# A change to a kernel

A Trainium2 kernel in raw Bass. Each change is traced through the code before it is run; then its result is given, and at the end why.

## The inputs

From the reference program:

~~~python
D_MODEL = 1024
BATCH = 1
SEQ = 256
DEPTH = 2
CHUNK = 64
N_MIXERS = 2
DA_HEADS = 8
DA_HEAD_DIM = 64
DA_V_DIM = 2 * DA_HEAD_DIM
DA_PROJ = 3 * DA_HEADS * 2 * DA_HEAD_DIM
Q_BLOCK = 128
GLA_HEADS = 4
GLA_KEY_WIDTH = D_MODEL // 2
GLA_VAL_WIDTH = D_MODEL
GLA_DK = GLA_KEY_WIDTH // GLA_HEADS
GLA_DV = GLA_VAL_WIDTH // GLA_HEADS
GLA_PROJ = 2 * GLA_KEY_WIDTH + 2 * GLA_VAL_WIDTH
GLA_GATE_RANK = 16
GLA_TAU = 16.0
FFN_DIM = 2816
N_EXPERTS = 8
TOP_K = 2
EXPERT_DIM = 3584
EXPERT_BLOCK = 256
NORM_EPS = 1e-6
kernel_name = "hybrid_diffattn_gla_moe_adaln_encoder"
_drawn_inputs = setup_inputs
def setup_inputs(seed: int = 0) -> dict:
    key = jax.random.key(seed)
    ks = iter(jax.random.split(key, 40))
    n_a = (DEPTH + 1) // 2
    n_b = DEPTH // 2
    D = D_MODEL
    def nrm(shape, scale):
        return jax.random.normal(next(ks), shape, jnp.float32) * scale
    def gain(shape):
        return 1.0 + nrm(shape, 0.05)
    return {
        "x": nrm((BATCH, SEQ, D), 1.0),
        "c": nrm((BATCH, D), 1.0),
        "ada_w": nrm((DEPTH, D, 6 * D), D ** -0.5),
        "ada_b": nrm((DEPTH, 6 * D), 0.02),
        "norm1_g": gain((DEPTH, D)),
        "norm2_g": gain((DEPTH, D)),
        "da_w_in": nrm((n_a, D, DA_PROJ), D ** -0.5),
        "da_q_gain": gain((n_a, 2, DA_HEAD_DIM)),
        "da_k_gain": gain((n_a, 2, DA_HEAD_DIM)),
        "da_lam_q1": nrm((n_a, DA_HEAD_DIM), 0.1),
        "da_lam_k1": nrm((n_a, DA_HEAD_DIM), 0.1),
        "da_lam_q2": nrm((n_a, DA_HEAD_DIM), 0.1),
        "da_lam_k2": nrm((n_a, DA_HEAD_DIM), 0.1),
        "da_subln_g": gain((n_a, DA_V_DIM)),
        "da_w_out": nrm((n_a, DA_HEADS * DA_V_DIM, D), (DA_HEADS * DA_V_DIM) ** -0.5),
        "gla_w_in": nrm((n_b, D, GLA_PROJ), D ** -0.5),
        "gla_w_a1": nrm((n_b, D, GLA_GATE_RANK), D ** -0.5),
        "gla_w_a2": nrm((n_b, GLA_GATE_RANK, GLA_KEY_WIDTH), GLA_GATE_RANK ** -0.5),
        "gla_b_a": nrm((n_b, GLA_KEY_WIDTH), 0.1),
        "gla_out_g": gain((n_b, GLA_DV)),
        "gla_w_out": nrm((n_b, GLA_VAL_WIDTH, D), GLA_VAL_WIDTH ** -0.5),
        "ffn_w1": nrm((n_a, D, FFN_DIM), D ** -0.5),
        "ffn_w3": nrm((n_a, D, FFN_DIM), D ** -0.5),
        "ffn_w2": nrm((n_a, FFN_DIM, D), FFN_DIM ** -0.5),
        "moe_router": nrm((n_b, D, N_EXPERTS), D ** -0.5),
        "moe_w1": nrm((n_b, N_EXPERTS, D, EXPERT_DIM), D ** -0.5),
        "moe_w3": nrm((n_b, N_EXPERTS, D, EXPERT_DIM), D ** -0.5),
        "moe_w2": nrm((n_b, N_EXPERTS, EXPERT_DIM, D), EXPERT_DIM ** -0.5),
    }
def setup_inputs(seed=0):
    import zlib
    import numpy as np
    out = dict(_drawn_inputs(seed))
    spreads = {}
    factors = {'da_k_gain': 3.006, 'da_lam_q1': 6.995, 'da_lam_k1': 8.0}
    for name, (base, spread) in spreads.items():
        noise = np.random.default_rng([zlib.crc32(name.encode()), seed]).standard_normal(out[name].shape)
        drawn = base * np.exp(spread * noise) if base else spread * noise
        out[name] = __import__('jax').numpy.asarray(drawn.astype(out[name].dtype))
    for name, factor in factors.items():
        out[name] = (out[name] * factor).astype(out[name].dtype)
    return out
~~~

## The kernel

This version passes the check below. Parts that the changes do not touch are left out, as marked.

~~~python
import math
from contextlib import ExitStack
import concourse.bass as bass
from concourse import mybir
ALU = mybir.AluOpType
ACT = mybir.ActivationFunctionType
AX_X = mybir.AxisListType.X
F32 = mybir.dt.float32
F32R = mybir.dt.float32r
I32 = mybir.dt.int32
P = 128
D = 1024
S = 256
TT = S // P
KT = D // P
# ... lines 16 to 27 left out
NE = 8
EF = 3584
FW = 512
# ... lines 31 to 37 left out
SLOT = KT * FW
SUB = 1024
PPC = SLOT // SUB
PIECES = 5
# ... lines 42 to 49 stand in the diff
    for f in range(NCH):
        order += [("w1", f), next(ada), ("w3", f), next(ada)]
        if f:
            order += [("w2", f - 1)]
# ... lines 54 to 61 left out
def stream_of_expert():
    order = []
# ... lines 64 to 68 left out
def build(nc, t):
    order = stream_before_experts()
    index = {key: i for i, key in enumerate(order)}
# ... lines 72 to 83 left out
    FQ = len(fpieces)
# ... lines 85 to 88 left out
    SPREAD_AT = 5
    PT_AT = g_last["w3", 0] + 5
# ... lines 91 to 97 stand in the diff
            return ctx.enter_context(nc.sbuf_tensor(name, shape, dt))
        def sem(name):
            return ctx.enter_context(nc.semaphore(name))
        with ExitStack() as of_mixers:
            def sb_mixer(name, shape):
                return of_mixers.enter_context(nc.sbuf_tensor(name, shape, F32))
# ... lines 104 to 107 left out
            hT = sb_mixer("hT", [P, KT, S])
            halves = sb_mixer("halves", [P, P])
            dist = sb_mixer("dist", [P, S])
# ... lines 111 to 119 left out
        ident = sb("ident", [P, P])
        ones = sb("ones", [P, P])
        tri = sb("tri", [P, P])
        slot_no = sb("slot_no", [P, P])
        NPAR = 8 + 16 + 16 + 96 + 5
        par = sb("par", [P, NPAR])
# ... lines 126 to 132 stand in the diff
        eps = sb("eps", [P, 4])
        gq = sb("gq", [P, 8])
        rstd = sb("rstd", [P, KT, S])
        work = sb("work", [P, 2, 2048])
# ... lines 137 to 141 left out
        posx = sb("posx", [P, 2, TT, NE])
        rt = sb("rt", [P, 9, TT * NE])
        Pm = sb("Pm", [P, TT, P], F32R)
        PmT = sb("PmT", [P, S], F32R)
        with ExitStack() as of_trunk:
            xT = of_trunk.enter_context(nc.sbuf_tensor("xT", [P, KT, S], F32))
            sq = of_trunk.enter_context(nc.sbuf_tensor("sq", [P, KT, S], F32))
# ... lines 149 to 157 stand in the diff
        s_const = sem("s_const")
        s_constv = sem("s_constv")
        s_tp = sem("s_tp")
        s_par = sem("s_par")
        s_cact = sem("s_cact")
# ... lines 163 to 168 stand in the diff
        s_root = sem("s_root")
        s_hp = sem("s_hp")
        s_h = sem("s_h")
        s_fill = sem("s_fill")
        s_evac = sem("s_evac")
# ... lines 174 to 209 left out
        s_st = sem("s_st")
        s_go = sem("s_go")
# ... lines 212 to 217 stand in the diff
        s_ht = sem("s_ht")
        s_hth = sem("s_hth")
        s_htl = sem("s_htl")
# ... lines 221 to 224 left out
        s_lgm = sem("s_lgm")
        s_rexp = sem("s_rexp")
# ... lines 227 to 229 left out
        w_free = sem("w_free")
# ... lines 231 to 247 left out
        s_xt2 = sem("s_xt2")
        s_xa = sem("s_xa")
# ... lines 250 to 254 left out
        s_chain = sem("s_chain")
        s_achain = sem("s_achain")
        s_gchain = sem("s_gchain")
# ... lines 258 to 264 stand in the diff
        wa2 = work[0:GLA_RANK, 1, 1536:2048]
        x_rows = work[:, :, 0:D]
# ... lines 267 to 286 left out
        x_acc = rstd[:, :, :].rearrange("p (t k) s -> p t (k s)", t=TT)
# ... lines 288 to 291 left out
        before, lower_e = work[:, 1, 0:P], work[:, 1, P:P + NE * NE].rearrange("p (e o) -> p e o", e=NE)
# ... lines 293 to 295 left out
        cmp_a = ada_acc[:, 0, 0:128].rearrange("p (t e o) -> p t e o", t=TT, e=NE)
        cmp_b = ada_acc[:, 0, 128:256].rearrange("p (t e o) -> p t e o", t=TT, e=NE)
# ... lines 298 to 303 left out
        def source(key):
            kind, i = key
# ... lines 306 to 319 left out
        def slot_view(i, k, n):
            return ring[:, i % SLOTS, 0:k * n].rearrange("p (k n) -> p k n", k=k)
        def expert_source(e, i):
            what, c, part = eorder[i]
            own = slice(e, e + 1) if isinstance(e, int) else bass.ds(e, 1)
# ... lines 325 to 333 left out
        def raw_tile(q):
            kind, f, j = fpieces[q]
# ... lines 336 to 348 left out
        def wait_landed(eng, i):
            eng.wait_ge(landed[i % SLOTS], 16 * (i // SLOTS + 1))
        block = ctx.enter_context(nc.Block())
        @block.sync
        def _(sp):
            sp.dma_start(x_rows, t["x"][0].rearrange("(t p) d -> p t d", p=P)).then_inc(s_small, 16)
            for r, name in ((88, "da_q_gain"), (89, "da_k_gain")):
                sp.dma_start(row_a[r:r + 1, :], t[name].rearrange("o m d -> o (m d)")).then_inc(s_small, 16)
            sp.dma_start(row_a[90:91, :], t["da_subln_g"]).then_inc(s_small, 16)
            sp.dma_start(row_a[91:93, :], t["gla_out_g"].rearrange("o (k p) -> (o k) p", p=P)).then_inc(s_small, 16)
            for j, name in enumerate(("da_lam_q1", "da_lam_k1", "da_lam_q2", "da_lam_k2")):
# ... lines 360 to 366 stand in the diff
                else:
                    sp.wait_ge(s_fill, 2 * proj_rank[key])
            def load(i, key):
                if i >= SLOTS:
                    wait_used(order[i - SLOTS])
                src, k, n = source(key)
                sp.dma_start(slot_view(i, k, n), src).then_inc(landed[i % SLOTS], 16)
            for i, key in enumerate(order):
                load(i, key)
                if key == ("w1", 1):
                    sp.wait_ge(s_o, H)
# ... lines 378 to 384 stand in the diff
                    if at - SLOTS < PRE:
                        wait_used(order[at - SLOTS])
                    else:
                        sp.wait_ge(slot_left, at - SLOTS - PRE + 1)
                    src, k, n = expert_source(m, i)
                    sp.dma_start(slot_view(at, k, n), src).then_inc(landed[at % SLOTS], 16)
            sp.wait_ge(s_fin, 1)
            for tt in range(TT):
                sp.dma_start(t["out"][0, tt * P:(tt + 1) * P, :], x_acc[:, tt, :]).then_inc(s_out, 16)
            sp.wait_ge(s_out, 16 * TT)
        @block.gpsimd
        def _(pool):
            n = [0]
            def link(ins):
                n[0] += 1
                ins.then_inc(s_gchain, 1)
                pool.wait_ge(s_gchain, n[0])
            nc.gpsimd.memset(ident[:], 0.0).then_inc(s_gchain, 1)
            nc.gpsimd.memset(ones[:], 1.0).then_inc(s_gchain, 1)
# ... lines 404 to 412 left out
            link(nc.gpsimd.iota(dist_i, pattern=[[-1, S]], base=P, channel_multiplier=1))
            link(nc.gpsimd.iota(slot_i, pattern=[[1, S]], base=0, channel_multiplier=0))
# ... lines 415 to 420 stand in the diff
                                    pattern=[[1, P]], channel_multiplier=-1)
            nc.gpsimd.affine_select(out=lower_e, in_=lower_e, compare_op=ALU.is_gt, fill=0.0, base=0,
                                    pattern=[[1, NE], [-1, NE]], channel_multiplier=0).then_inc(s_tables, 1)
            pool.wait_ge(s_xa, 4)
            for m in range(1, NE):
                for n in range(4):
                    tt, half = divmod(n, 2)
                    dst = x_acc[:, tt, half * 512:(half + 1) * 512]
                    pool.wait_ge(s_scb, 4 * (m - 1) + n + 1)
                    nc.gpsimd.tensor_tensor(dst, dst, scattered[:, n % 2, :], ALU.add).then_inc(s_add, 1)
        @block.tensor
        def _(pe):
            mm = nc.tensor.matmul
# ... lines 434 to 437 left out
            nc.tensor.transpose(psum[7][:, 128:176], row_b[0:48, :], ident[0:48, 0:48]).then_inc(s_tp, 1)
            for b in range(4):
                for j in range(2):
                    for i in range(TT):
                        last = nc.tensor.transpose(psum[b][:, j * S + i * P:j * S + (i + 1) * P],
                                                   x_rows[:, i, (2 * b + j) * P:(2 * b + j + 1) * P], ident[:])
# ... lines 444 to 455 stand in the diff
                    pe.wait_ge(s_sq, 8 * n + k + 1)
                    last = mm(psum[6][:, 0:S], ones[:], sq[:, k, :], start=(k == 0), stop=(k == KT - 1))
                if k == KT - 1:
                    last.then_inc(s_ssq, 1)
            def half_project(key, ready, token_major, g):
# ... lines 461 to 465 left out
                if f >= 4:
                    pe.wait_ge(s_evac, f - 3)
# ... lines 468 to 484 left out
            def qk_sums(f):
                pe.wait_ge(s_qsq, f + 1)
                if f >= 2:
# ... lines 488 to 498 stand in the diff
                    qk_sums(2 * (i - 1))
# ... lines 500 to 512 left out
            def turn_map(h):
# ... lines 514 to 519 left out
                nc.tensor.transpose(psum[4][:, 2 * P:3 * P], a["d1"][:, P:S], ident[:]).then_inc(s_pt, 1)
# ... lines 521 to 568 left out
            def ffn_out(f):
                n = ffn_width(f) // P
                for j in range(n):
# ... lines 572 to 587 left out
                    last.then_inc(w_free, 1)
            for f in range(NCH):
# ... lines 590 to 592 left out
                if f:
                    ffn_out(f - 1)
# ... lines 595 to 601 stand in the diff
            last.then_inc(s_a1, 1)
            h2 = (hT, s_h, 16)
# ... lines 604 to 671 left out
            pe.wait_ge(s_evac, 24)
# ... lines 673 to 691 left out
            half_project(("out1", 1), (oT, s_gn, 0), False, 0)
# ... lines 693 to 728 stand in the diff
                            for tt in range(TT):
                                last = mm(psum[bank][:, k * P:(k + 1) * P], h[:, tt, own], Pm[:, tt, :],
                                          start=(tt == 0), stop=(tt == TT - 1))
                    last.then_inc(s_gt, 1)
            def spread(m):
                pe.wait_ge(s_eye, m)
                for n in range(4):
                    tt, half = divmod(n, 2)
                    to, own = PmT[:, tt * P:(tt + 1) * P], slice(half * 512, (half + 1) * 512)
                    mm(psum[2 + n][:, :], to, hg_1[0][:, (m - 1) % 2, own], start=True, stop=False)
                    mm(psum[2 + n][:, :], to, hg_1[1][:, (m - 1) % 2, own], start=False, stop=True).then_inc(s_sct, 1)
# ... lines 740 to 747 left out
            def expert(m):
                for q in range(EQ):
# ... lines 750 to 792 left out
                    last.then_inc(w_free, 1)
# ... lines 794 to 815 left out
                        gather(m + 1)
# ... lines 817 to 823 stand in the diff
            pe.wait_ge(s_ovf, 1)
# ... lines 825 to 832 left out
        def _(act):
            A = nc.scalar.activation
            n_link = [0]
            def link(ins):
                n_link[0] += 1
                ins.then_inc(s_achain, 1)
                act.wait_ge(s_achain, n_link[0])
# ... lines 840 to 844 left out
            rows(row_a, 40, t["ada_b"][0:1].rearrange("l (k p) -> (l k) p", p=P), 48)
# ... lines 846 to 851 stand in the diff
                if n == 0:
                    act.wait_ge(s_constv, 1)
                for k in range(KT):
                    act.wait_ge(s_x, 8 * n + k + 1)
                    A(sq[:, k, :], xT[:, k, :], ACT.Square).then_inc(s_sq, 1)
            tiles_done = [0]
            def split_up_to(q_end):
                while tiles_done[0] <= min(q_end, FQ - 1):
                    q = tiles_done[0]
                    kind, f, j = fpieces[q]
                    wait_landed(act, index[kind, f])
                    act.wait_ge(w_free, q + 1)
                    A(split_tile(w_hi, q), raw_tile(q), ACT.Copy).then_inc(hi_done, 1)
                    tiles_done[0] += 1
# ... lines 866 to 872 stand in the diff
                        A(hg_hi[:, k, :], sq[:, k, :], ACT.Identity, bias=mod[:, l, c + k:c + k + 1]).then_inc(s_nr, 1)
                    else:
                        A(hT[:, k, :], hT[:, k, :], ACT.Identity, bias=mod[:, l, c + k:c + k + 1]).then_inc(s_h, 1)
            def evac(f, dst, func=ACT.Copy):
                act.wait_ge(s_fill, f + 1)
                A(dst, psum[f % 4][:, :], func).then_inc(s_evac, 1)
            def root(dst, src, kind):
                A(dst, src, ACT.Sqrt, bias=eps[:, kind:kind + 1]).then_inc(s_root, 1)
            def load_sqrt_table():
# ... lines 882 to 888 stand in the diff
                    act.wait_ge(s_qn, f - 1)
                root(rstd[:, 2 * (f % 2) + 2:2 * (f % 2) + 4, :], psum[4 + f % 2][:, :], 1)
            for b in range(4):
                act.wait_ge(s_xt, b + 1)
                A(xT[:, 2 * b:2 * b + 2, :], psum[b][:, :], ACT.Copy).then_inc(s_x, 2)
# ... lines 894 to 899 stand in the diff
                if f < 4:
# ... lines 901 to 903 left out
                A(sq[:, 2 * (f % 4):2 * (f % 4) + 2, :], psum[f % 4][:, :], ACT.Square).then_inc(s_qsq, 1)
# ... lines 905 to 1011 left out
            def split_to(Q_end, m_end):
                while tiles_done[0] <= min(Q_end, piece_no(m_end, EQ - 1)):
# ... lines 1014 to 1017 left out
                    act.wait_ge(w_free, Q + 1)
                    A(w_hi[:, Q % PIECES, :], raw_piece(m, q), ACT.Copy).then_inc(hi_done, 1)
                    tiles_done[0] += 1
            act.wait_ge(s_gn, 8)
# ... lines 1022 to 1038 stand in the diff
                for g in range(2):
                    last = A(hg_1[0][:, m % 2, g * 512:(g + 1) * 512], psum[g][:, :], ACT.Copy)
                last.then_inc(s_gh, 1)
            def take_spread(m, n):
# ... lines 1043 to 1045 left out
                A(scattered[:, n % 2, :], psum[2 + n][:, :], ACT.Copy).then_inc(s_scb, 1)
            def high_out(m):
                act.wait_ge(s_yt, m + 1)
                act.wait_ge(s_gge, m + 1)
                for half in range(2):
                    own = slice(half * 512, (half + 1) * 512)
                    last = A(hg_1[0][:, m % 2, own], y_raw[:, own], ACT.Copy, scale=gcol[:, 0:1])
                last.then_inc(s_yh, 1)
            def load_over(e, m, i):
# ... lines 1055 to 1057 left out
                act.dma_start(slot_view(at, k, n), src).then_inc(landed[at % SLOTS], 16)
# ... lines 1059 to 1120 left out
        def _(dve):
            v = nc.vector
            n_link = [0]
            def link(ins):
                n_link[0] += 1
# ... lines 1126 to 1131 stand in the diff
            v.tensor_scalar(gq[:, 0:1], par[:, QG:QG + 1], 1.0, None, ALU.mult)
            v.tensor_scalar(gq[:, 1:2], par[:, QG + 1:QG + 2], math.sqrt(DH), None, ALU.mult)
            v.tensor_scalar(gq[:, 2:3], par[:, QG + 2:QG + 3], (1.0 - LAMBDA_INIT) * math.sqrt(P), None, ALU.mult)
            link(v.tensor_scalar(gq[:, 3:5], par[:, QG + 3:QG + 5], math.sqrt(DV), None, ALU.mult))
# ... lines 1136 to 1141 stand in the diff
            link(v.memset(dist[0:64, 192:256], HIDDEN))
            dve.wait_ge(s_small, 16 * 14)
            v.tensor_tensor(lam_pr[:, 0, :], lam_in[:, 0, :], lam_in[:, 1, :], ALU.mult)
            link(v.tensor_tensor(lam_pr[:, 1, :], lam_in[:, 2, :], lam_in[:, 3, :], ALU.mult))
            v.tensor_reduce(lam[:, 0:2], lam_pr, AX_X, ALU.add).then_inc(s_lam, 1)
            dve.wait_ge(s_lam, 1)
            dve.sem_inc(s_constv, 1)
            dve.wait_ge(s_lame, 1)
# ... lines 1150 to 1164 stand in the diff
                            dve.wait_ge(s_modp, n - 1)
                        v.tensor_scalar(acc, w[:, 0, :], c_act[:, 0:1], None, ALU.mult).then_inc(s_ada, 1)
                    else:
                        dve.wait_ge(s_ada, chunk * (KT - 1) + k)
                        step = v.scalar_tensor_tensor(acc, w[:, k, :], c_act[:, k:k + 1], acc, ALU.mult, ALU.add)
                        if k == KT - 1:
                            step.then_inc(ada_used, 1)
                        else:
                            step.then_inc(s_ada, 1)
                    ada_done[0] += 1
            def mod_third(l, third):
                dve.wait_ge(s_modp, 6 * l + third + 1)
                m = mod[:, l, 8 * third:8 * third + 8]
                for half in range(2):
                    last = v.tensor_reduce(m[:, 4 * half:4 * half + 4],
                                           psum[6 + half][:, :].rearrange("p (j c) -> p j c", j=4), AX_X, ALU.add)
                link(last)
                v.tensor_tensor(m, m, par[:, AB + 48 * l + 8 * third:AB + 48 * l + 8 * third + 8],
# ... lines 1183 to 1198 stand in the diff
                    dve.wait_ge(w_free, PIECES + FQ)
# ... lines 1200 to 1213 stand in the diff
                dve.wait_ge(s_evac, f + 1)
                dst = (bufA if f < 4 else bufB)[:, 2 * (f % 4):2 * (f % 4) + 2, :]
                r = rstd[:, 2 * (f % 2) + 2:2 * (f % 2) + 4, :]
# ... lines 1217 to 1224 left out
            def biased(h):
# ... lines 1226 to 1238 left out
                v.tensor_reduce(nm[:, 2:4], a["t0"], AX_X, ALU.max, negate=True).then_inc(s_mx, 1)
# ... lines 1240 to 1295 left out
            for k in range(KT):
                dve.wait_ge(s_nr, k + 1)
                v.scalar_tensor_tensor(hg_lo[:, k, :], sq[:, k, :], mod[:, 0, 24 + k:25 + k],
                                       hg_hi[:, k, :].bitcast(F32), ALU.add, ALU.subtract).then_inc(s_h, 1)
            for q, (what, f, j) in enumerate(fpieces):
                split_up_to(q + AHEAD)
                if what == "w3":
# ... lines 1303 to 1309 left out
                    v.tensor_tensor(hid_lo[:, f % 2, j // 2, o:o + S], prod_f[:, g % 4, :],
                                    hid_hi[:, f % 2, j // 2, o:o + S].bitcast(F32), ALU.subtract).then_inc(s_hidl, 1)
# ... lines 1312 to 1315 left out
            for m in range(KT):
                if m < 6:
                    dve.wait_ge(s_y, m // 2 + 1)
                else:
                    dve.wait_ge(w_free, PIECES + FQ)
                v.scalar_tensor_tensor(xT[:, m, :], psum[m // 2][:, (m % 2) * S:(m % 2 + 1) * S],
                                       mod[:, 0, 40 + m:41 + m], xT[:, m, :], ALU.mult, ALU.add).then_inc(s_x, 1)
            gains(2)
            invert_root(2)
# ... lines 1325 to 1331 stand in the diff
                v.scalar_tensor_tensor(le[:, tt, :], lz[:, tt, :], -1.0, lz[:, tt, :], ALU.mult, ALU.max).then_inc(s_zb, 1)
            dve.wait_ge(s_ln, 1)
            v.scalar_tensor_tensor(la, lz, 0.0, le, ALU.min, ALU.subtract).then_inc(s_la, 1)
# ... lines 1335 to 1338 left out
            v.tensor_tensor(d16, b16[:, :, CHUNK - 1:CHUNK].to_broadcast([P, GH * NC, CHUNK]), b16,
                            ALU.subtract).then_inc(s_dd, 1)
            dve.wait_ge(s_evac, 20)
# ... lines 1342 to 1366 left out
            for g in range(GH):
# ... lines 1368 to 1372 left out
                dve.wait_ge(s_evac, 25 + g)
# ... lines 1374 to 1381 left out
            r3 = [rt[:, j, :].rearrange("p (t e) -> p t e", t=TT) for j in range(9)]
            sel, tmp, ex, lg = r3[0], r3[3], r3[4], r3[5]
# ... lines 1384 to 1419 stand in the diff
                for tt in range(TT):
                    last = v.tensor_scalar(Pm[:, tt, :], slot_no[:], posx[:, int(m >= NE), tt, own], None, ALU.is_equal)
                last.then_inc(s_P, 1)
            def gates_of(e):
# ... lines 1424 to 1429 stand in the diff
                link(v.tensor_scalar(gate[:, tt, :], ex[:, tt, :], mx[:, 4 + tt:5 + tt], None, ALU.mult))
            gates_of(0)
# ... lines 1432 to 1435 left out
            def overflow_table():
# ... lines 1437 to 1448 left out
                v.tensor_copy(ovi[:, :], rt[:, 5, 0:2 * OVER]).then_inc(s_ovf, 1)
# ... lines 1450 to 1462 left out
            def raw_out(m):
                dve.wait_ge(w_free, PIECES + piece_no(m, EQ))
                for half in range(2):
                    own = slice(half * 512, (half + 1) * 512)
                    last = v.tensor_tensor(y_raw[:, own], psum[2 + half][:, :], g2bc[:, own], ALU.mult)
                last.then_inc(s_yt, 1)
            def low_out(m):
                dve.wait_ge(s_yh, m + 1)
                for half in range(2):
                    own = slice(half * 512, (half + 1) * 512)
# ... lines 1473 to 1475 left out
            def expert(m, over=None):
                m_end = max(m, NE - 1)
                split_to(piece_no(m, AHEAD - 1), m_end)
                for q in range(EQ):
# ... lines 1480 to 1492 left out
                    if q - 1 in TURN_AT:
                        turn = TURN_AT[q - 1]
                        dve.wait_ge(s_hdh, ECH * m + turn + 1)
                        for b in range(parts_of(turn)):
                            own = slice(b * 512, (b + 1) * 512)
# ... lines 1498 to 1511 left out
                if m >= NE - 1:
# ... lines 1513 to 1516 left out
                    for n in range(4):
                        tt, half = divmod(n, 2)
# ... lines 1519 to 1557 left out
~~~

## The check

Each version is built for the chip and then run in the instruction-level simulator with its race detector on. The run must end, and the outputs must be finite and agree with the reference within bounds. A version can fail by a data race, a semaphore race, a deadlock, NaN or inf, wrong values, a read of memory that it has not written, or a refusal by the build. The simulator fills memory that was never written with NaN and refuses most reads of bytes that still belong to an earlier tile. The race detector takes semaphore waits and drains, with what follows from them, as order. Queue order serves between TensorE's matmuls and transposes, except in the row-tile case below; on another engine it does not order a compute instruction's write after an earlier compute instruction's read, whatever the distance. It also counts as data races, when nothing orders them, two engines on one PSUM bank and 32-partition quadrant, reads included; two matmuls from different row tiles of one tiling mode into one bank and quadrant; and two Pool instructions in which different Q7 cores both read or both write the same 16 partitions, the cores being counted from each operand's start partition. A wait on an engine's compute instruction covers its earlier compute instructions. Most reads of SBUF or PSUM bytes last written under another tensor's name are refused, padding included.

## Change 1, to the kernel above

~~~diff
--- before.py
+++ after.py
@@ -42,8 +42,9 @@
 OVER = 3
 AHEAD = PIECES - 1
 def stream_before_experts():
-    ada = iter([("ada0", i) for i in range(12)] + [("ada1", i) for i in range(12)])
-    order = [next(ada) for _ in range(4)]
+    ada = iter([("ada0", i) for i in range(4, 12)] + [("ada1", i) for i in range(12)])
+    by_columns = [("ada0", i) for i in (2, 3, 0, 1)]
+    order = list(by_columns)
     for i in range(6):
         order += [("in0", i), next(ada)]
     order += [("out0", i) for i in range(2)]
@@ -91,7 +92,9 @@
     GAIN_AT = g_last["w3", 1] + 5
     GATHER_AT = g_last["w3", ECH - 1] + 5
     proj_rank = {k: i + 1 for i, k in enumerate([k for k in order if k[0][:-1] in ("in", "out")])}
-    ada_rank = {k: i + 1 for i, k in enumerate([k for k in order if k[0].startswith("ada")])}
+    by_columns = order[0:4]
+    ada_order = [k for k in order if k[0].startswith("ada") and k not in by_columns]
+    ada_rank = {k: i + 1 for i, k in enumerate(ada_order)}
     ROOT = {"norm0": 0, "qk": 1, "sub": 9, "norm1": 13, "norm2": 14, "gla": 15, "norm3": 19}
     with ExitStack() as ctx:
         def sb(name, shape, dt=F32):
@@ -126,7 +129,7 @@
         C0, N1, N2, AB, QG = 0, 8, 24, 40, 136
         c_act = sb("c_act", [P, KT])
         lam = sb("lam", [P, 4])
-        router = sb("router", [P, KT, NE])
+        fold = sb("fold", [P, NE])
         mod = sb("mod", [P, 2, 48])
         ada_acc = sb("ada_acc", [P, 2, 1024])
         cols = sb("cols", [P, 4, KT])
@@ -149,9 +152,14 @@
         h_lo = sb("h_lo", [P, TT, D], F32R)
         h_hi = sb("h_hi", [P, TT, D], F32R)
         SUB_BANKS = (6, 0, 1, 2)
+        ROW_BANKS = (4, 5, 2, 3)
+        X_BANKS = (4, 5, 7, 4)
+        H_BANKS = (2, 3, 4, 5)
         psum = [ctx.enter_context(nc.psum_tensor(f"bank{i}", [P, 512], F32)) for i in range(8)]
         s_small = sem("s_small")
         s_late = sem("s_late")
+        s_blank = sem("s_blank")
+        s_router = sem("s_router")
         landed = [sem(f"landed{i}") for i in range(SLOTS)]
         s_ada = sem("s_ada")
         ada_used = sem("ada_used")
@@ -163,6 +171,9 @@
         s_xt = sem("s_xt")
         s_x = sem("s_x")
         s_modp = sem("s_modp")
+        s_cwide = sem("s_cwide")
+        s_row = sem("s_row")
+        s_rowe = sem("s_rowe")
         s_mod = sem("s_mod")
         s_sq = sem("s_sq")
         s_ssq = sem("s_ssq")
@@ -212,6 +223,8 @@
         s_goe = sem("s_goe")
         s_gss = sem("s_gss")
         s_gn = sem("s_gn")
+        s_lgr = sem("s_lgr")
+        s_lge = sem("s_lge")
         s_lg = sem("s_lg")
         s_sel = sem("s_sel")
         s_pos = sem("s_pos")
@@ -258,7 +271,10 @@
         dist_i = sq[:, 0, :].bitcast(I32)
         slot_i = sq[:, 1, :].bitcast(I32)
         row_a, row_b = sq[:, 2, 0:P], sq[:, 3, 0:P]
+        c_wide = work[:, 0, 1024:1280].rearrange("p (k c) -> p k c", k=KT)
         lam_in = sq[:, 4, :].rearrange("p (j d) -> p j d", j=4)
+        router = dist[:, :].rearrange("p (k n) -> p k n", k=KT)
+        logits = ada_acc[:, 1, 0:S]
         lam_pr = sq[:, 5, 0:2 * DH].rearrange("p (j d) -> p j d", j=2)
         ba_row = work[:, 0, 1280:1792]
         wa1 = work[:, 0, 1792:1920].rearrange("p (k n) -> p k n", k=KT)
@@ -360,7 +376,9 @@
                 sp.dma_start(lam_in[:, j, :], t[name][0:1, :].to_broadcast([P, DH])).then_inc(s_small, 16)
             def wait_used(key):
                 kind, f = key
-                if kind.startswith("ada"):
+                if key in by_columns:
+                    sp.wait_ge(s_row, by_columns.index(key) + 1)
+                elif kind.startswith("ada"):
                     sp.wait_ge(ada_used, ada_rank[key])
                 elif kind in ("w1", "w3", "w2"):
                     sp.wait_ge(lo_done, fpiece[kind, f, ffn_width(f) // P - 1] + 1)
@@ -378,7 +396,8 @@
                     sp.dma_start(ba_row[:, :], t["gla_b_a"][0:1, :].to_broadcast([P, 512])).then_inc(s_late, 16)
                     sp.dma_start(wa1[:, :, :], t["gla_w_a1"][0].rearrange("(k p) n -> p k n", p=P)).then_inc(s_late, 16)
                     sp.dma_start(wa2[:, :], t["gla_w_a2"][0]).then_inc(s_late, 16)
-                    sp.dma_start(router[:, :, :], t["moe_router"][0].rearrange("(k p) n -> p k n", p=P)).then_inc(s_late, 16)
+            sp.wait_ge(s_blank, 1)
+            sp.dma_start(router[:, :, 0:NE], t["moe_router"][0].rearrange("(k p) n -> p k n", p=P)).then_inc(s_router, 16)
             for m in range(NE):
                 for i in range(PER):
                     at = ring_slot(m, i)
@@ -415,6 +434,8 @@
             for j, width in enumerate((D, DH, P, DV)):
                 last = nc.gpsimd.memset(eps[:, j:j + 1], width * EPS)
             last.then_inc(s_const, 1)
+            pool.wait_ge(w_free, PIECES + FQ)
+            nc.gpsimd.memset(dist[:, :], 0.0).then_inc(s_blank, 1)
             pool.wait_ge(s_gn, 8)
             link(nc.gpsimd.memset(lower_e, 1.0))
             nc.gpsimd.affine_select(out=before, in_=ones[:], compare_op=ALU.is_gt, fill=0.0, base=0,
@@ -444,12 +465,28 @@
                 last.then_inc(s_xt, 1)
             def turn_third(l, third):
                 n = 6 * l + third
-                pe.wait_ge(ada_used, 2 * n + 2)
-                if n:
-                    pe.wait_ge(s_mod, n)
+                pe.wait_ge(ada_used, 2 * n - 2)
+                pe.wait_ge(s_mod, n)
                 for j in range(8):
                     last = nc.tensor.transpose(psum[6 + j // 4][:, (j % 4) * P:(j % 4 + 1) * P],
                                                ada_acc[:, n % 2, j * P:(j + 1) * P], ident[:])
+                last.then_inc(s_modp, 1)
+            def row_of_third(r):
+                i = index[by_columns[r]]
+                w = slot_view(i, KT, FW)
+                wait_landed(pe, i)
+                if r >= 2:
+                    pe.wait_ge(s_x, 8)
+                for k in range(KT):
+                    j = k % 4
+                    last = mm(psum[ROW_BANKS[r]][32 * j:32 * (j + 1), :], c_wide[:, k, :], w[:, k, :],
+                              start=(k < 4), stop=(k >= 4))
+                last.then_inc(s_row, 1)
+            def columns_of_third(r):
+                pe.wait_ge(s_rowe, 2 * r + 2)
+                for j in range(8):
+                    last = mm(psum[6 + r][:, j:j + 1], ada_acc[:, r, j * P:(j + 1) * P], ones[:, 0:1],
+                              start=True, stop=True)
                 last.then_inc(s_modp, 1)
             def norm_sums(n, tiles=range(KT)):
                 for k in tiles:
@@ -488,11 +525,16 @@
                     pe.wait_ge(s_root, ROOT["qk"] + f - 1)
                 mm(psum[4 + f % 2][:, :], halves[:], sq[:, 2 * (f % 4):2 * (f % 4) + 2, :],
                    start=True, stop=True).then_inc(s_qss, 1)
+            pe.wait_ge(s_par, 1)
+            pe.wait_ge(s_cwide, 1)
+            row_of_third(0)
             norm_sums(0)
-            pe.wait_ge(s_par, 1)
+            row_of_third(1)
             pe.wait_ge(s_root, ROOT["norm0"] + 1)
-            turn_third(0, 0)
-            turn_third(0, 1)
+            columns_of_third(0)
+            row_of_third(2)
+            row_of_third(3)
+            columns_of_third(1)
             for i in range(6):
                 project(("in0", i), (hT, s_h, 0), token_major=(i >= 4))
                 if 1 <= i <= 4:
@@ -595,7 +637,7 @@
                     turn_third(*((0, 5) if f == 1 else (1, f - 2)))
             ffn_out(NCH - 1)
             norm_sums(2)
-            pe.wait_ge(s_late, 64)
+            pe.wait_ge(s_late, 48)
             for k in range(KT):
                 pe.wait_ge(s_h, 16 + k + 1)
                 last = mm(psum[4][0:GLA_RANK, 0:S], wa1[:, k, :], hT[:, k, :], start=(k == 0), stop=(k == KT - 1))
@@ -693,36 +735,47 @@
             norm_sums(3, range(0, 2))
             half_project(("out1", 1), (oT, s_gn, 0), False, 1)
             norm_sums(3, range(2, KT))
-            for tt in range(TT):
-                for k in range(KT):
-                    pe.wait_ge(s_h, 24 + k + 1)
-                    last = mm(psum[4][:, tt * NE:(tt + 1) * NE], hT[:, k, tt * P:(tt + 1) * P], router[:, k, :],
-                              start=(k == 0), stop=(k == KT - 1))
-            last.then_inc(s_lg, 1)
-            pe.wait_ge(s_evac, 32)
             def tokens_first(n, src, bank, done):
                 tt, half = divmod(n, 2)
                 for k in range(4):
                     last = nc.tensor.transpose(psum[bank][:, k * P:(k + 1) * P],
                                                src[:, half * 4 + k, tt * P:(tt + 1) * P], ident[:])
                 last.then_inc(done, 1)
+            pe.wait_ge(s_x, 32)
             for n in range(4):
-                tokens_first(n, hT, n, s_ht)
-            for n in range(4):
-                if n >= 2:
-                    pe.wait_ge(s_xa, n - 1)
-                tokens_first(n, xT, 5 + n % 2, s_xt2)
+                if n == 3:
+                    pe.wait_ge(s_xa, 1)
+                tokens_first(n, xT, X_BANKS[n], s_xt2)
+            pe.wait_ge(s_router, 16)
+            for k in range(KT):
+                j = k % 4
+                pe.wait_ge(s_h, 24 + k + 1)
+                last = mm(psum[6][32 * j:32 * (j + 1), 0:S], router[:, k, :], hT[:, k, :], start=(k < 4), stop=(k >= 4))
+            last.then_inc(s_lgr, 1)
+            pe.wait_ge(s_evac, 32)
+            tokens_first(0, hT, H_BANKS[0], s_ht)
+            pe.wait_ge(s_lge, 1)
+            pe.wait_ge(s_xa, 4)
+            for tt in range(TT):
+                last = mm(psum[7][:, S + tt * NE:S + (tt + 1) * NE], logits[:, tt * P:(tt + 1) * P], fold[:],
+                          start=True, stop=True)
+            last.then_inc(s_lg, 1)
+            for n in (1, 2):
+                tokens_first(n, hT, H_BANKS[n], s_ht)
             pe.wait_ge(s_tables, 1)
             pe.wait_ge(s_sel, 1)
             selT = rt[:, 0, :].rearrange("p (t e) -> p t e", t=TT)
             mm(psum[7][:, 0:NE], before, selT[:, 0, :], start=True, stop=True)
             mm(psum[7][:, NE:2 * NE], before, selT[:, 1, :], start=True, stop=False)
-            mm(psum[7][:, NE:2 * NE], ones[:], selT[:, 0, :], start=False, stop=True)
+            mm(psum[7][:, NE:2 * NE], ones[:], selT[:, 0, :], start=False, stop=True).then_inc(s_pos, 1)
             mm(psum[7][:, 2 * NE:3 * NE], ones[:], selT[:, 0, :], start=True, stop=False)
             mm(psum[7][:, 2 * NE:3 * NE], ones[:], selT[:, 1, :], start=False, stop=True).then_inc(s_pos, 1)
+            tokens_first(3, hT, H_BANKS[3], s_ht)
             def gather(m):
                 pe.wait_ge(s_P, m + 1)
                 for h, banks in ((h_hi, (0, 1)), (h_lo, (6, 7))):
+                    if m == 0 and h is h_lo:
+                        pe.wait_ge(s_htl, 4)
                     for g, bank in enumerate(banks):
                         for k in range(4):
                             own = slice((4 * g + k) * P, (4 * g + k + 1) * P)
@@ -817,7 +870,6 @@
                 if m >= NE - 1:
                     spread(m + 1)
             pe.wait_ge(s_hth, 4)
-            pe.wait_ge(s_htl, 4)
             gather(0)
             for m in range(NE):
                 expert(m)
@@ -846,6 +898,7 @@
             rows(row_b, 0, t["ada_b"][1:2].rearrange("l (k p) -> (l k) p", p=P), 48)
             act.wait_ge(s_par, 1)
             A(c_act[:], par[:, C0:C0 + KT], ACT.Silu).then_inc(s_cact, 1)
+            A(c_wide[:, :, 0:1], par[:, C0:C0 + KT].rearrange("p (k o) -> p k o", o=1), ACT.Silu).then_inc(s_cwide, 1)
             act.wait_ge(s_lam, 1)
             A(lam[:, 2:4], lam[:, 0:2], ACT.Exp).then_inc(s_lame, 1)
             def squares(n):
@@ -866,7 +919,7 @@
             def shift(n):
                 l, second = divmod(n, 2)
                 c = 24 if second else 0
-                act.wait_ge(s_mod, 6 * l + (4 if second else 1))
+                act.wait_ge(s_mod, 6 * l + (4 if second else 1) if n else 2)
                 for k in range(KT):
                     act.wait_ge(s_hp, 8 * n + k + 1)
                     if n == 1:
@@ -882,7 +935,7 @@
                 link(A(small[:, 0, 14:15], eps[:, 0:1], ACT.Sqrt))
             def norm_root(n):
                 act.wait_ge(s_ssq, n + 1)
-                root(rstd[:, 0, :], psum[6][:, 0:S], 0)
+                root(sq[:, 0, :] if n == 3 else rstd[:, 0, :], psum[6][:, 0:S], 0)
             def qk_root(f):
                 act.wait_ge(s_qss, f + 1)
                 if f >= 2:
@@ -894,6 +947,10 @@
             act.wait_ge(s_const, 1)
             squares(0)
             norm_root(0)
+            for r in range(4):
+                act.wait_ge(s_row, r + 1)
+                A(ada_acc[:, r // 2, (r % 2) * FW:(r % 2 + 1) * FW], psum[ROW_BANKS[r]][:, :],
+                  ACT.Copy).then_inc(s_rowe, 1)
             shift(0)
             for f in range(8):
                 act.wait_ge(s_fill, f + 1)
@@ -1022,17 +1079,19 @@
             split_to(piece_no(0, AHEAD - 1), NE - 1)
             squares(3)
             norm_root(3)
+            for n in range(4):
+                act.wait_ge(s_xt2, n + 1)
+                tt, half = divmod(n, 2)
+                A(x_acc[:, tt, half * 512:(half + 1) * 512], psum[X_BANKS[n]][:, :], ACT.Copy).then_inc(s_xa, 1)
             shift(3)
+            act.wait_ge(s_lgr, 1)
+            A(logits, psum[6][:, 0:S], ACT.Copy).then_inc(s_lge, 1)
             for n in range(4):
                 act.wait_ge(s_ht, n + 1)
                 tt, half = divmod(n, 2)
-                A(h_hi[:, tt, half * 512:(half + 1) * 512], psum[n][:, :], ACT.Copy).then_inc(s_hth, 1)
-            for n in range(4):
-                act.wait_ge(s_xt2, n + 1)
-                tt, half = divmod(n, 2)
-                A(x_acc[:, tt, half * 512:(half + 1) * 512], psum[5 + n % 2][:, :], ACT.Copy).then_inc(s_xa, 1)
+                A(h_hi[:, tt, half * 512:(half + 1) * 512], psum[H_BANKS[n]][:, :], ACT.Copy).then_inc(s_hth, 1)
             act.wait_ge(s_lgm, 1)
-            A(rt[:, 4, :], rt[:, 3, :], ACT.Exp).then_inc(s_rexp, 1)
+            A(rt[:, 4, :], rt[:, 4, :], ACT.Exp).then_inc(s_rexp, 1)
             link(A(small[:, 1, 15:16], ones[:, 0:1], ACT.Silu))
             def gathered(m):
                 act.wait_ge(s_gt, 2 * m + 1)
@@ -1126,6 +1185,7 @@
                 ins.then_inc(s_chain, 1)
                 dve.wait_ge(s_chain, n_link[0])
             dve.wait_ge(s_tp, 1)
+            v.memset(c_wide, 0.0)
             v.tensor_copy(par[:, 0:88], psum[7][:, 0:88])
             v.tensor_copy(par[:, 136:141], psum[7][:, 88:93])
             link(v.tensor_copy(par[:, 88:136], psum[7][:, 128:176]))
@@ -1136,6 +1196,7 @@
             v.memset(rt[:, 8, :], 0.0).then_inc(s_par, 1)
             dve.wait_ge(s_const, 1)
             v.tensor_copy(slot_no[:], slot_i[:, 0:P])
+            v.tensor_reduce(fold[:], ident[:, :].rearrange("p (j c) -> p c j", j=4)[:, 0:NE, :], AX_X, ALU.add)
             link(v.tensor_copy(dist[:], dist_i))
             link(v.tensor_scalar(tri[:], tri[:], 1.0 / GLA_TAU, None, ALU.mult))
             link(v.scalar_tensor_tensor(dist[:], dist[:], -1.0, dist[:], ALU.mult, ALU.min))
@@ -1150,15 +1211,14 @@
             link(v.tensor_tensor(lam[:, 0:1], lam[:, 3:4], lam[:, 2:3], ALU.subtract))
             link(v.tensor_scalar(lam[:, 0:1], lam[:, 0:1], -LAMBDA_INIT, None, ALU.add))
             dve.wait_ge(s_cact, 1)
-            ada_order = [key for key in order if key[0].startswith("ada")]
             ada_done = [0]
             def ada_steps(count):
                 for _ in range(count):
                     chunk, k = divmod(ada_done[0], KT)
                     key = ada_order[chunk]
-                    n = chunk // 2
+                    n = 6 * int(key[0][3]) + key[1] // 2
                     w = slot_view(index[key], KT, FW)
-                    acc = ada_acc[:, n % 2, (chunk % 2) * FW:(chunk % 2 + 1) * FW]
+                    acc = ada_acc[:, n % 2, (key[1] % 2) * FW:(key[1] % 2 + 1) * FW]
                     if k == 0:
                         wait_landed(dve, index[key])
                         if n >= 2:
@@ -1183,16 +1243,17 @@
                                 ALU.add).then_inc(s_mod, 1)
             def gains(n):
                 l, second = divmod(n, 2)
-                dve.wait_ge(s_mod, 6 * l + (5 if second else 2))
+                dve.wait_ge(s_mod, 6 * l + (5 if second else 2) if n else 1)
                 c = 32 if second else 8
                 g = (N2 if second else N1) + 8 * l
                 link(v.scalar_tensor_tensor(cols[:, n, :], mod[:, l, c:c + 8], 1.0, par[:, g:g + 8], ALU.add, ALU.mult))
                 link(v.tensor_scalar(cols[:, n, :], cols[:, n, :], math.sqrt(D), None, ALU.mult))
             def invert_root(n):
                 dve.wait_ge(s_root, ROOT[f"norm{n}"] + 1)
-                link(v.reciprocal(rstd[:, 0, :], rstd[:, 0, :]))
+                r = sq[:, 0, :] if n == 3 else rstd[:, 0, :]
+                link(v.reciprocal(r, r))
             def normalise(n):
-                r = rstd[:, 0, :]
+                r = sq[:, 0, :] if n == 3 else rstd[:, 0, :]
                 if n == 3:
                     dve.wait_ge(s_fill, 8 * (n + 1))
                 if n == 2:
@@ -1200,14 +1261,15 @@
                 for k in range(KT):
                     v.scalar_tensor_tensor((sq if n == 1 else hT)[:, k, :], xT[:, k, :], cols[:, n, k:k + 1], r, ALU.mult,
                                            ALU.mult).then_inc(s_hp, 1)
-            ada_steps(2 * KT)
+            def third_in_columns(r, third):
+                dve.wait_ge(s_modp, r + 1)
+                v.tensor_tensor(mod[:, 0, 8 * third:8 * third + 8], psum[6 + r][:, 0:8],
+                                par[:, AB + 8 * third:AB + 8 * third + 8], ALU.add).then_inc(s_mod, 1)
             invert_root(0)
-            ada_steps(KT)
-            mod_third(0, 0)
-            ada_steps(KT)
-            mod_third(0, 1)
+            third_in_columns(0, 1)
             gains(0)
             normalise(0)
+            third_in_columns(1, 0)
             ada_steps(2 * KT)
             for f in range(8):
                 dve.wait_ge(s_root, ROOT["qk"] + f + 1)
@@ -1325,7 +1387,7 @@
             normalise(2)
             mod_third(1, 4)
             ada_steps(KT)
-            dve.wait_ge(s_late, 64)
+            dve.wait_ge(s_late, 48)
             for tt in range(TT):
                 dve.wait_ge(s_z, tt + 1)
                 link(v.tensor_tensor(lz[:, tt, :], psum[4 + tt][:, :], ba_row[:, :], ALU.add))
@@ -1384,36 +1446,25 @@
             mx = rt[:, 6, :]
             dve.wait_ge(s_tables, 1)
             dve.wait_ge(s_lg, 1)
-            link(v.tensor_copy(lg, psum[4][:, 0:TT * NE].rearrange("p (t e) -> p t e", t=TT)))
+            link(v.tensor_copy(lg, psum[7][:, S:S + TT * NE].rearrange("p (t e) -> p t e", t=TT)))
+            all_pairs = [P, TT, NE, NE]
+            mine = rt[:, 5, :].rearrange("p (t e o) -> p t e o", t=TT, o=1).to_broadcast(all_pairs)
+            other = rt[:, 5, :].rearrange("p (t o e) -> p t o e", t=TT, o=1).to_broadcast(all_pairs)
+            lower = lower_e.rearrange("p (t e) o -> p t e o", t=1).to_broadcast(all_pairs)
+            v.tensor_tensor(cmp_a, other, mine, ALU.is_gt)
+            link(v.tensor_tensor(cmp_b, other, mine, ALU.is_equal))
+            link(v.tensor_tensor(cmp_b, cmp_b, lower, ALU.mult))
+            link(v.tensor_tensor(cmp_a, cmp_a, cmp_b, ALU.add))
+            link(v.tensor_reduce(tmp, cmp_a, AX_X, ALU.add))
+            v.tensor_scalar(sel, tmp, 1.5, None, ALU.is_lt).then_inc(s_sel, 1)
+            link(v.tensor_reduce(mx[:, 0:TT], lg, AX_X, ALU.max, negate=True))
             for tt in range(TT):
-                mine = rt[:, 5, tt * NE:(tt + 1) * NE].rearrange("p (e o) -> p e o", o=1).to_broadcast([P, NE, NE])
-                other = rt[:, 5, tt * NE:(tt + 1) * NE].rearrange("p (o e) -> p o e", o=1).to_broadcast([P, NE, NE])
-                link(v.tensor_tensor(cmp_a[:, tt], other, mine, ALU.is_gt))
-                link(v.tensor_tensor(cmp_b[:, tt], other, mine, ALU.is_equal))
-                link(v.tensor_tensor(cmp_b[:, tt], cmp_b[:, tt], lower_e, ALU.mult))
-                link(v.tensor_tensor(cmp_a[:, tt], cmp_a[:, tt], cmp_b[:, tt], ALU.add))
-                link(v.tensor_reduce(tmp[:, tt, :], cmp_a[:, tt], AX_X, ALU.add))
-                link(v.tensor_reduce(mx[:, tt:tt + 1], lg[:, tt, :], AX_X, ALU.max, negate=True))
-            link(v.tensor_scalar(sel, tmp, 1.5, None, ALU.is_lt))
-            dve.sem_inc(s_sel, 1)
-            for tt in range(TT):
-                link(v.tensor_scalar(tmp[:, tt, :], lg[:, tt, :], mx[:, tt:tt + 1], None, ALU.add))
-            dve.sem_inc(s_lgm, 1)
-            for n in range(4):
-                tt, half = divmod(n, 2)
-                own = slice(half * 512, (half + 1) * 512)
-                dve.wait_ge(s_hth, n + 1)
-                dve.wait_ge(s_xt2, 4)
-                v.tensor_tensor(h_lo[:, tt, own], psum[n][:, :], h_hi[:, tt, own].bitcast(F32),
-                                ALU.subtract).then_inc(s_htl, 1)
-            dve.wait_ge(s_rexp, 1)
-            link(v.tensor_tensor(ex, ex, sel, ALU.mult))
+                last = v.tensor_scalar(ex[:, tt, :], lg[:, tt, :], mx[:, tt:tt + 1], None, ALU.add)
+            last.then_inc(s_lgm, 1)
+            dve.wait_ge(s_sel, 1)
             dve.wait_ge(s_pos, 1)
-            over_b = rt[:, 8, 0:NE]
-            link(v.tensor_scalar(over_b, psum[7][:, 2 * NE:3 * NE], P + 0.5, None, ALU.is_gt))
             pos = psum[7][:, 0:TT * NE].rearrange("p (t e) -> p t e", t=TT)
             link(v.scalar_tensor_tensor(tmp, pos, 1.0, sel, ALU.add, ALU.mult))
-            v.tensor_scalar(posx[:, 1, :, :], tmp, -1.0 - P, None, ALU.add)
             link(v.tensor_scalar(posx[:, 0, :, :], tmp, -1.0, None, ALU.add))
             def dispatch(m, e):
                 own = slice(e, e + 1) if isinstance(e, int) else bass.ds(e, 1)
@@ -1424,6 +1475,19 @@
                 own = slice(e, e + 1) if isinstance(e, int) else bass.ds(e, 1)
                 v.tensor_copy(gsel[:, :], gate[:, :, own].rearrange("p t o -> p (t o)")).then_inc(s_gs, 1)
             dispatch(0, 0)
+            v.tensor_scalar(posx[:, 1, :, :], tmp, -1.0 - P, None, ALU.add)
+            over_b = rt[:, 8, 0:NE]
+            dve.wait_ge(s_pos, 2)
+            link(v.tensor_scalar(over_b, psum[7][:, 2 * NE:3 * NE], P + 0.5, None, ALU.is_gt))
+            dve.wait_ge(s_xt2, 4)
+            for n in range(4):
+                tt, half = divmod(n, 2)
+                own = slice(half * 512, (half + 1) * 512)
+                dve.wait_ge(s_hth, n + 1)
+                v.tensor_tensor(h_lo[:, tt, own], psum[H_BANKS[n]][:, :], h_hi[:, tt, own].bitcast(F32),
+                                ALU.subtract).then_inc(s_htl, 1)
+            dve.wait_ge(s_rexp, 1)
+            link(v.tensor_tensor(ex, ex, sel, ALU.mult))
             link(v.tensor_reduce(mx[:, 2:4], ex, AX_X, ALU.add))
             link(v.reciprocal(mx[:, 4:6], mx[:, 2:4]))
             for tt in range(TT):
~~~

### Trace

1. The hunks in order.
   - Stream order: ada0 chunks 2, 3, 0, 1 come first.
   - `ada_rank` now skips those four keys.
   - `router` is replaced by `fold` [P, 8].
   - New bank tuples are ROW (4,5,2,3), X (4,5,7,4) and H (2,3,4,5).
   - New semaphores: s_blank, s_router, s_cwide, s_row, s_rowe, s_lgr, s_lge.
   - New views: `c_wide` on `work`, `router` on `dist`, `logits` on `ada_acc`.
   - SP: `wait_used` uses s_row, and the router DMA moves behind s_blank.
   - Pool: memset of `dist`.
   - PE: `turn_third` counts, `row_of_third`, `columns_of_third`, the start-up order, s_late 48.
   - PE tail: x turns first, router logits in bank 6, `fold` in bank 7, s_pos incremented twice, the s_htl wait moved into `gather`.
   - ACT: `c_wide`, shift(0) wait, root into `sq` for n = 3, row evacuation, reordered tail.
   - DVE: `c_wide` memset, `fold`, `ada_steps` indices, `third_in_columns`, batched top-2, `s_pos` 1 then 2, late `h_lo`.

2. Stream counts. `ada` now yields 8 + 12 = 20 keys, and 24 - 4 = 20 were drawn after the head before. DVE drops 2KT + KT + KT = 32 steps, which are the four chunks. For n = 2, `turn_third` waits `ada_used` >= 2, meaning chunks ada0 4 and 5, and s_mod >= 2. For n = 11 it waits 20, the full count. The s_ada arithmetic starts at chunk 0 and each chunk adds 7, so `chunk * (KT - 1) + k` holds. This closes.

3. `c_wide` is columns 1024:1280 of `work`, 8 × 32 values, clear of `x_rows` (0:1024) and `ba_row` (from 1280). Does ACT write it before the DVE zero lands? The memset precedes the instruction carrying `.then_inc(s_par, 1)`, and ACT has `act.wait_ge(s_par, 1)`. PE waits s_cwide. The bytes are written before the first read.

4. `row_of_third`: k = 0..3 start quadrants 0..3, and k = 4..7 add to the same quadrants. A start clears bits by bank and quadrant only, as the Trainium skill's PSUM page states, so the four groups do not clear one another. They are different column tiles with one row tile. Row 32j holds the partial sum and the other 31 rows are zero, so `columns_of_third` summing 128 partitions against `ones` gives the third. Rows 0 and 1 (chunks 2, 3) give third 1, and rows 2 and 3 give third 0, matching `third_in_columns(0, 1)` and `(1, 0)`.

5. Banks at start-up. Banks 2 and 3 for rows 2 and 3 wait `s_x` 8, after ACT's four evacuations. Bank 6 is rewritten only after `s_root` 1, and bank 7 after s_par. DVE's chunk n = 2 write to `ada_acc[:, 0]` waits `s_modp` >= 1, which follows PE's reading of ACT's copies; n = 3 waits 2. Each reuse has a wait.

6. Is `gains(0)` early with s_mod 1? It reads `mod[:, 0, 8:16]`, which is third 1, written first. Shift(0) reads 0:8 with s_mod 2. Closed.

7. Router on `dist`: 256 columns = 8 × 32. Pool zeroes it after `w_free` >= PIECES + FQ, then s_blank, then the DMA with s_router, then PE's wait. All 32 columns are written, so no NaN columns enter. The tensors that may overlay `dist` after the mixers close are in lines left out; nothing printed but the router DMA writes it between the memset and the read. SP waiting on s_blank follows every load in `order`, and the FFN needs none of the later loads, so there is no cycle. `fold[p, c]` is 1 where p mod 32 = c, so the fold matmul adds the four quadrants.

8. Root for n = 3 goes to `sq[:, 0, :]`. PE's squares sums are complete by s_ssq 4 before ACT writes, and `invert_root` and `normalise` use the same view. That frees `rstd` for `x_acc`, which ACT now fills early.

9. X and H banks. X turn 3 rewrites bank 4 after s_xa 1. H turn 0 uses bank 2 after s_evac 32. H turns 1, 2 and 3 use banks 3, 4 and 5 after `pe.wait_ge(s_xa, 4)`. Fold output goes to bank 7 columns 256:272 after X turn 2 (bank 7) is evacuated by s_xa 4. The bank 6 logits follow s_h, hence the root's read of bank 6. These are ordered.

10. Bank 7 in the routing part. PE waits s_sel; DVE read lg from bank 7 with a `link` before producing sel, so that earlier read is ordered. PE then issues five matmuls to `psum[7]`. The third ends `mm(psum[7][:, NE:2 * NE], ones[:], selT[:, 0, :], start=False, stop=True).then_inc(s_pos, 1)`. The fourth and fifth write `psum[7][:, 2 * NE:3 * NE]`, and the fifth makes s_pos 2.

11. What does DVE do at s_pos 1? It has `dve.wait_ge(s_sel, 1)`, `dve.wait_ge(s_pos, 1)`, then `scalar_tensor_tensor(tmp, pos, 1.0, sel, ...)` with `pos = psum[7][:, 0:TT * NE]`. That reads bank 7, columns 0:16, all four quadrants. The wait covers matmuls 1 to 3. Matmuls 4 and 5 sit behind no wait for DVE, and DVE's `dve.wait_ge(s_pos, 2)` comes only after `dispatch(0, 0)`. Could disjoint columns excuse it? The Trainium skill's PSUM page says a different address in the same bank and quadrant still collides, and the check counts this between two engines, reads included. Before the change the single increment sat on the fifth matmul; that protection is gone for this read.

12. Remaining places. `over_b` reads bank 7 after s_pos 2. `gather(0)` writes banks 6 and 7 only after s_htl 4, and DVE makes those increments after `over_b`. H banks are reused by later work after s_hth 4 and s_htl 4. `posx[:, 1]` is written while its input `tmp` stays unchanged, so the delay is harmless. Nothing here fails earlier.

13. Forecast: values should come out right and nothing hangs, but PE's last two position matmuls and DVE's read of `pos` touch bank 7 in the same quadrants with no order either way. That holds in every schedule as an unordered pair, so the race detector should report a PSUM bank conflict.

Verdict before the run: it fails with a data race (chance of passing: 4 in 100).

### Result

The version failed with a data race.

~~~text
PsumBankConflict: PSUM bank conflict (core 0): DVE READ(bank7) and the earlier PE WRITE(bank7) both use PSUM bank 7, partitions 0-31, and nothing orders them: the earlier instruction is PE instruction #2431 and engine DVE is only synchronized with PE instructions through #2429.
Prior Instruction I-3839 :  PE Matmult out=[dt.float32@bank7_set+16:[[512, 128], [1, 8]]] in=[dt.float32@rt_set+8:[[144, 128], [1, 8]], dt.float32@ones_set:[[128, 128], [1, 128]]] start_tensor_calc=False stop_tensor_calc=True tile_size=(128, 128) tile_position=(0, 0)  update:S[s_pos]++1
Current Instruction I-16184 : DVE TensorScalarPtr wait:S[s_pos]>=1 out=[dt.float32@rt_set+48:[[144, 128], [1, 16]]] in=[dt.float32@bank7_set:[[512, 128], [1, 16]], 1, dt.float32@rt_set:[[144, 128], [1, 16]]] op0=AluOpType.add reverse0=False op1=AluOpType.mult reverse1=False apply_transpose=False is_tensor_scalar_addr=False is_scalar_tensor_tensor=True is_tensor_tensor_scan=False negate_second_output=False  update:S[s_chain]++1
~~~

## Trying a fix

Step 11 found this. The message's PE #2431 (I-3839, `bank7_set+16`) is the fifth matmul; DVE's read I-16184, at `s_pos` 1, is covered only through #2429, the third. A repair must separate banks; bank 6, already drained at `s_lge`, keeps the early read.

~~~diff
--- before.py
+++ after.py
@@ -769,6 +769,6 @@
             mm(psum[7][:, NE:2 * NE], before, selT[:, 1, :], start=True, stop=False)
             mm(psum[7][:, NE:2 * NE], ones[:], selT[:, 0, :], start=False, stop=True).then_inc(s_pos, 1)
-            mm(psum[7][:, 2 * NE:3 * NE], ones[:], selT[:, 0, :], start=True, stop=False)
-            mm(psum[7][:, 2 * NE:3 * NE], ones[:], selT[:, 1, :], start=False, stop=True).then_inc(s_pos, 1)
+            mm(psum[6][:, 2 * NE:3 * NE], ones[:], selT[:, 0, :], start=True, stop=False)
+            mm(psum[6][:, 2 * NE:3 * NE], ones[:], selT[:, 1, :], start=False, stop=True).then_inc(s_pos, 1)
             tokens_first(3, hT, H_BANKS[3], s_ht)
             def gather(m):
@@ -1479,5 +1479,5 @@
             over_b = rt[:, 8, 0:NE]
             dve.wait_ge(s_pos, 2)
-            link(v.tensor_scalar(over_b, psum[7][:, 2 * NE:3 * NE], P + 0.5, None, ALU.is_gt))
+            link(v.tensor_scalar(over_b, psum[6][:, 2 * NE:3 * NE], P + 0.5, None, ALU.is_gt))
             dve.wait_ge(s_xt2, 4)
             for n in range(4):
~~~

The first three matmuls alone fill bank 7 before DVE reads `pos`. ACT's logits read of bank 6 precedes the totals by `s_lge`, DVE reads them at `s_pos` 2, and `gather(0)` rewrites banks 6 and 7 only after `s_htl` 4, which follows `over_b`. No count changes. The remaining risk is a later fault in the reordered tail, partly in left-out lines, that this first report hid. Chance of passing: 88 in 100.

The patched version passed the check.

The run confirms that the bank 7 report is gone and that the check finds no second fault behind it; the patched version was not run on a chip. The patch cures the fault and keeps DVE's early read of `pos`. "A repair must separate banks" is too strong: moving `dve.wait_ge(s_pos, 2)` ahead of that read would also order it, at the cost of that overlap.

## Why change 1 failed

What decides the case is the rule in the Trainium skill's PSUM page: two engines are kept apart by bank and 32-partition quadrant, not by column. Before the change the one `s_pos` increment sat on the last of the five matmuls, so all five writes to bank 7 preceded the read.

A run on a chip could go wrong: by that page, a TensorE write and a VectorE read overlapping in one bank and quadrant raise `PSUM_COLLISION`, and colliding reads mostly return wrong data. Whether the two overlap in a given run is a matter of timing.

The trace in hindsight. The forecast was right. Steps 10 and 11 decided it and hold. Step 7 rested in part on left-out lines about what overlays `dist`; the failing run does not settle it, while the patched version keeps those lines and passed the check. It also keeps the bank choices of steps 5 and 9.

To carry over. When a change signals a reader earlier in a run of matmuls, list every PSUM write issued after the moved increment that does not itself wait for the reader, and compare banks and quadrants, not columns, with what the reader touches before a wait that covers that write.
